# A change to a kernel

A Trainium2 kernel in Tile. Each change is traced through the code before it is run; then its result is given, and at the end why.

## The inputs

From the reference program:

~~~python
D_MODEL = 1024
BATCH = 1
SEQ = 128
DEPTH = 2
DEC_BATCH = 1
DEC_SEQ = 512
PAST_LEN = 128
GRID_W = 64
W_MIX = D_MODEL
W_RET = 3 * D_MODEL // 8
H_RET = 6
DK_RET = W_RET // H_RET
DV_RET = W_RET // H_RET
W_SSD = 3 * D_MODEL // 8
P_SSD = 64
H_SSD = W_SSD // P_SSD
N_SSD = 128
G_SSD = 2
SSD_CONV = 4
CONV_CH = W_SSD + 2 * G_SSD * N_SSD
W_LRU = W_MIX - W_RET - W_SSD
LRU_BLOCKS = 4
LRU_BW = W_LRU // LRU_BLOCKS
LRU_CONV = 4
LRU_C = 8.0
D_FF = ((8 * D_MODEL // 3 + 127) // 128) * 128
FFN_CONV = 3
CHUNK = 64
ROPE_BASE = 10000.0
EPS = 1e-6
IN_DIM = 4 * W_RET + W_SSD + CONV_CH + H_SSD + 2 * W_LRU
kernel_name = "hybrid_ret_ssd_rglru_diffusion_step"
F32 = jnp.float32
~~~

The reference program's inputs, by name, type and shape:

~~~text
x_prompt: float32 [1, 128, 1024]
x_sample: float32 [1, 512, 1024]
c: float32 [1, 1024]
c_ctx: float32 [1024]
state_ret: float32 [1, 2, 2, 6, 64, 64]
state_ssd: float32 [1, 2, 2, 6, 128, 64]
state_lru: float32 [1, 2, 2, 256]
w_ada: float32 [2, 1024, 6144]
b_ada: float32 [2, 6144]
norm1_g: float32 [2, 1024]
norm2_g: float32 [2, 1024]
w_in: float32 [2, 1024, 3334]
ret_decay: float32 [2, 2, 6]
ret_norm_g: float32 [2, 384]
ssd_conv_w: float32 [2, 4, 896]
ssd_conv_b: float32 [2, 896]
ssd_dt_bias: float32 [2, 2, 6]
ssd_a_log: float32 [2, 2, 6]
ssd_d: float32 [2, 6]
ssd_norm_g: float32 [2, 384]
lru_conv_w: float32 [2, 4, 256]
lru_conv_b: float32 [2, 256]
lru_w_a: float32 [2, 2, 4, 64, 64]
lru_b_a: float32 [2, 2, 256]
lru_w_x: float32 [2, 2, 4, 64, 64]
lru_b_x: float32 [2, 2, 256]
lru_lambda: float32 [2, 2, 256]
w_out: float32 [2, 1024, 1024]
ffn_w_up: float32 [2, 1024, 5632]
ffn_conv_w: float32 [2, 3, 5632]
ffn_conv_b: float32 [2, 5632]
ffn_w_down: float32 [2, 2816, 1024]
final_norm_g: float32 [1024]
~~~

## The kernel

This version passes the check below. Parts that the changes do not touch are left out, as marked.

~~~python
import math
from contextlib import ExitStack
import numpy as np
import concourse.bass as bass
import concourse.tile as tile
from concourse import mybir
from concourse._compat import with_exitstack
F32 = mybir.dt.float32
F32R = mybir.dt.float32r
AF = mybir.ActivationFunctionType
ALU = mybir.AluOpType
D = 1024
# ... lines 13 to 24 stand in the diff
def tcol(t):
    return slice(coff(t), coff(t) + 128)
_PSPEC = [
    ("ng", (2, 2, 8)), ("cs", (2, 7, 5)), ("cl", (2, 2, 5)), ("cf", (2, 44, 4)),
# ... lines 29 to 40 left out
class Clock:
    def __init__(self):
        self.t = {k: 0.0 for k in ("PE", "ACT", "DVE", "POOL", "SP", "DMA")}
        self.ready, self.read, self.fin, self.n_pe = {}, {}, 0.0, 0
        self.table, self.cold, self.dep = None, 0.0, 0.0
    def now(self):
        return self.t["PE"]
    def add(self, eng, cost, lat, ins, outs):
        start = max(self.t[eng], self.dep)
        self.dep = 0.0
# ... lines 51 to 67 left out
        fin = start + cost + lat
# ... lines 69 to 74 left out
        self.fin = max(self.fin, fin)
        return fin
    def free(self, n):
        return max([r[0] for r in self.read.get(n, {}).values()] + [self.ready.get(n, (0.0,))[0]])
# ... lines 79 to 86 left out
def tname(x):
    n = getattr(getattr(x, "tensor", x), "name", None)
    return n if n and not n.startswith(SHARED) else None
class Slots:
    def __init__(self, clk, real):
        self.clk, self.real, self.names = clk, real, {}
    def tile(self, shape, dt, tag=None, name=None, bufs=1, **kw):
        if tag is not None:
            kw["tag"] = tag
        t = self.real.tile(shape, dt, name=name, bufs=bufs, **kw)
        if tag is not None:
            L = self.names.setdefault(tag, [])
            L.append(tname(t))
            if len(L) > bufs and L[-1]:
                self.clk.inherit(L[-1], L[-1 - bufs])
        return t
class Engine:
    def __init__(self, clk, real, key):
        self.clk, self.real, self.key = clk, real, key
    def __getattr__(self, fn):
        real = getattr(self.real, fn)
# ... lines 108 to 123 left out
        self.clk.n = n
        c = self.clk
        ns = sum(1 for x in aps[1:] if size(x) == 1 and n > 1)
# ... lines 127 to 132 left out
            tp = kw.get("tile_position")
# ... lines 134 to 170 left out
        c.add(self.key, cost, lat, [x for x in map(tname, ins) if x], [x for x in map(tname, outs) if x])
@with_exitstack
def kernel_body(ctx: ExitStack, tc: tile.TileContext, a: dict, o: dict):
    nc = tc.nc
    clk = Clock()
    PE, ACT, DVE, POOL, SP = (Engine(clk, e, k) for e, k in (
        (nc.tensor, "PE"), (nc.scalar, "ACT"), (nc.vector, "DVE"), (nc.gpsimd, "POOL"), (nc.sync, "SP")))
    const = Slots(clk, ctx.enter_context(tc.tile_pool(name="const", bufs=1)))
    strm = Slots(clk, ctx.enter_context(tc.tile_pool(name="strm", bufs=1)))
    dram = ctx.enter_context(tc.tile_pool(name="dram", bufs=2, space=bass.MemoryType.DRAM))
    ps_mm = ctx.enter_context(tc.tile_pool(name="ps_mm", bufs=2, space=bass.MemoryType.PSUM))
    ps_at = ctx.enter_context(tc.tile_pool(name="ps_at", bufs=4, space=bass.MemoryType.PSUM))
    class Pools:
        def __init__(self):
            self.open = {}
        def enter(self, key, name, side=None):
            cm = tc.tile_pool(name=name, bufs=1, side=side, reuse_waits="tile")
            self.open[key] = (cm, Slots(clk, cm.__enter__()))
        def exit(self, key):
            cm, _ = self.open.pop(key)
            cm.__exit__(None, None, None)
# ... lines 192 to 207 stand in the diff
        freed[kind] += [clk.fin] * n
    def small(n, name, bufs=2):
        return const.tile([128, n], F32, tag=name, name=name, bufs=bufs)
    def f(ap):
        return ap.bitcast(F32)
# ... lines 213 to 216 left out
    threads = []
    class Thread:
        def __init__(self, gen, prio):
            self.gen, self.prio, self.wake = gen, prio, clk.now()
    def spawn(gen, prio=1):
        threads.append(Thread(gen, prio))
    def step(t):
# ... lines 224 to 242 stand in the diff
        n_pe = clk.n_pe
        t_begin, stall[0] = clk.now(), 0.0
        while True:
            run_threads()
# ... lines 247 to 253 left out
            if n > 5000:
                def where(g):
                    r = []
                    while g is not None and g.gi_frame is not None:
                        r.append(f"{g.gi_frame.f_code.co_name}:{g.gi_frame.f_lineno} " + str({k: v for k, v in g.gi_frame.f_locals.items() if k in 't d c'.split() and isinstance(v, int)}))
                        g = g.gi_yieldfrom
                    return " > ".join(r)
                print(where(gen), live)
# ... lines 262 to 309 stand in the diff
            if self.n_split <= i:
# ... lines 311 to 319 stand in the diff
    SP.dma_start(craw, a["cT"])
    cst = const.tile([128, 6, 128], F32, name="cst")
    SP.dma_start(cst, a["cst"])
    x = []
    def load_x(key, src):
        pl.enter("xp", key, side="right")
        x[:] = [pl["xp"].tile([128, D], F32, tag=f"x{t}", name="x") for t in range(5)]
        for t in range(5):
            SP.dma_start(x[t], src[t])
# ... lines 329 to 337 stand in the diff
    epsb = const.tile([128, 1], F32, name="epsb")
    DVE.memset(epsb, EPS)
    h_hi = const.tile([128, 8, NT], F32R, name="h_hi")
    h_lo = const.tile([128, 8, NT], F32R, name="h_lo")
    for hh in (h_hi, h_lo):
        DVE.memset(f(hh[:, :, 128:130]), 0.0)
    def P(name, *idx):
        off, shape = _POFF[name]
        n = int(np.prod(shape[len(idx):]))
        k = 0
        for i, d in zip(idx, shape):
            k = k * d + i
        return par[:, off + k * n: off + (k + 1) * n]
# ... lines 351 to 353 left out
        ACT.activation(e, e, AF.Exp, scale=-1.0)
# ... lines 355 to 373 left out
    def setup():
        spi, spo = small(32, "spi", 1), small(32, "spo", 1)
        o_ret, o_al = _POFF["retd"][0], _POFF["alog"][0]
        DVE.tensor_scalar(spi, par[:, o_ret:o_ret + 32], -1.0, None, ALU.mult)
        yield from softplus(spo, spi, 32)
        DVE.tensor_scalar(lg.rearrange("p a b c -> p (a b c)"), spo[:, 0:24], -1.0, None, ALU.mult)
        DVE.tensor_scalar(lam4, spo[:, 24:32], 4.0, None, ALU.mult)
        DVE.tensor_scalar(lam8, spo[:, 24:32], -8.0, None, ALU.mult)
        for l in range(2):
            for d in range(2):
                DVE.tensor_scalar(e1[:, l, :, :, d], lg[:, l, d, :].rearrange("p (j u) -> p u j", u=2), P("idx", d),
                                  None, ALU.mult)
                DVE.tensor_scalar(e2[:, l, :, d], lg[:, l, d, :], P("idx", 2 + d), None, ALU.mult)
        yield
        ACT.activation(negA, par[:, o_al:o_al + 24], AF.Exp)
        ACT.activation(e1, e1, AF.Exp)
        ACT.activation(e2, e2, AF.Exp)
        ACT.activation(g128, lg, AF.Exp, scale=128.0)
        yield
        DVE.tensor_scalar(negA, negA, -1.0, None, ALU.mult)
        DVE.tensor_scalar(e1, e1, 0.125, None, ALU.mult)
    def fm_piece(ps, w, ks, piece):
        hi, lo = w
        c0, c1 = PIECES[piece]
        for k in ks:
            for w_, h_, first, last in ((hi, h_hi, k == 0, False), (hi, h_lo, False, False), (lo, h_hi, False, k == 7)):
                PE.matmul(ps[:, 190 + c0:190 + c1], w_[:, 128 * k:128 * k + 128], h_[:, k, c0:c1], start=first, stop=last)
    def fm_job(then):
        ps, = yield from get("mm")
        w = ws.take()
        for kp in range(4):
# ... lines 405 to 411 left out
    def consume(then, ps):
        rel_ = lambda: rel("mm")
        yield from then(ps[:, 190:832], rel_)
    def fm_primed(thens):
        wps = []
        while mods.get("h", 0) & 7 != 7:
            yield
        for _ in thens:
            ps, = yield from get("mm")
            w = ws.take()
            for ks in (range(0, 4), range(4, 8)):
                fm_piece(ps, w, ks, 0)
                yield
            wps.append((w, ps))
        while mods["h"] != 31:
            yield
        mods["h"] = 0
        for (w, ps), then in zip(wps, thens):
            for ks in (range(0, 4), range(4, 8)):
                fm_piece(ps, w, ks, 1)
                if ks[0]:
                    ws.done()
                    spawn(consume(then, ps), 0)
                yield
    def can(kind, n=1, keep=0):
        cap = {"mm": 2, "at": 4}[kind]
        return live[kind] + n + keep <= cap and sum(1 for x in freed[kind] if x > clk.now()) <= cap - live[kind] - n
    def bank(spare, keep):
        while not spare:
            if can("mm"):
                p, = yield from get("mm")
                left = [2]
# ... lines 444 to 448 left out
            elif can("at", 1, keep):
                p, = yield from get("at")
                spare.append((p, lambda: rel("at")))
# ... lines 452 to 458 stand in the diff
            back()
        n = 0
        while n < len(ks):
            hi, lo = ws.take()
            m = min(2, len(ks) - n)
            for kk in range(m):
# ... lines 465 to 467 left out
                first, last = n + kk == 0, n + kk == len(ks) - 1
                s = slice(kk * ncol, (kk + 1) * ncol)
                for t in range(5):
# ... lines 471 to 478 left out
                    if t == 4 and kk == m - 1:
                        ws.done()
                    if last or t % 2:
                        yield 1
                yield 1
# ... lines 484 to 539 stand in the diff
            g = pl["gn"].tile([128, 1024], F32, tag=f"gate{st}", name="gate")
            SP.dma_start(g, mods["g", l, r][st:st + 1, :].to_broadcast([128, 1024]))
            res.append(g)
        mods["gate", l, r] = res
    def split(hi, lo, src, eng=None):
        ACT.activation(hi, src, AF.Copy)
# ... lines 546 to 558 stand in the diff
        else:
# ... lines 560 to 584 stand in the diff
                ACT.activation(hi, hf[:, sl, :], AF.Copy)
            else:
                DVE.tensor_copy(hi, hf[:, sl, :])
            clk.dep = clk.fin
            eng = pick(DVE=0.6, POOL=1.22)
            (DVE if eng == "DVE" else POOL).tensor_tensor(lo, hf[:, sl, :], f(hi), ALU.subtract)
            yield
# ... lines 592 to 594 left out
        tmp = pl["gn"].tile([128, 512], F32, tag="gt", name="gt", bufs=2)
        DVE.tensor_tensor(tmp[:, :n], ps, g[:, cols], ALU.mult)
        (DVE if pick(DVE=0.6, POOL=1.22) == "DVE" else POOL).tensor_tensor(x[t][:, cols], x[t][:, cols], tmp[:, :n], ALU.add)
    def conv(dst, ps, w, right, rel_):
        nt = right + 2
        ACT.activation(dst, ps, AF.Identity, scale=w[:, 1:2], bias=w[:, nt:nt + 1])
# ... lines 601 to 606 left out
    SEGS = (slice(0, 128), slice(130, NT))
    def lru(l, c, X, Y, done):
        fb = pl["fb"]
# ... lines 610 to 658 left out
            G = pl["fb"].tile([128, NT], F32, tag=tag, name="G")
# ... lines 660 to 681 left out
        ps, = yield from get("at")
# ... lines 683 to 693 left out
        pt, = yield from get("at")
# ... lines 695 to 703 left out
        dr = dram.tile([60, 128], F32, tag="cTd", name="cTd")
# ... lines 705 to 737 left out
        xs = pl["fb"].tile([128, 384], F32, tag=f"xs{t}", name="xs")
# ... lines 739 to 755 left out
        pp = yield from get("at", 2)
# ... lines 757 to 792 left out
        ps, = yield from get("at")
# ... lines 794 to 824 left out
        rel("tok", 2)
        S["y", t] = y
    def ssd_norm(l, S, t):
# ... lines 828 to 834 stand in the diff
        DVE.reciprocal(ss, ss)
        DVE.tensor_scalar(y, y, ss, None, ALU.mult)
        rel("tok")
    def ssd_fin(l, S, t):
        yt, = yield from get("tok")
        ps, = yield from get("at")
# ... lines 841 to 864 left out
        dst, t2 = yield from get("tok", 2)
# ... lines 866 to 945 left out
    def ret_out(l, R, t):
        qT, kT, v, Dm = R["q", t], R["k", t], R["v", t], R["D"]
        T3 = yield from get("tok", 4)
        pp = yield from get("at", 2)
# ... lines 950 to 955 left out
        A = [t_.rearrange("p (j i) -> p j i", j=3) for t_ in A]
# ... lines 957 to 960 left out
        if t > 0:
            while "chain" not in R:
                yield 1
            pp = yield from get("at", 2)
# ... lines 965 to 981 left out
        if t > 0:
            DVE.tensor_tensor(oo, oo, pa[:, 0:384], ALU.add)
        else:
# ... lines 985 to 991 stand in the diff
        yield
        sq = tmp
        ACT.activation(sq, oo, AF.Square)
# ... lines 995 to 997 left out
        ACT.activation(var, var, AF.Sqrt, scale=1.0 / 64.0, bias=epsb)
# ... lines 999 to 1002 left out
        ps, = yield from get("at")
# ... lines 1004 to 1016 left out
    def job(units, gen_fn):
        jobs.append(gen_fn)
        ws.desc.extend(units)
    def hook(fn):
        def g():
            fn()
            if False:
                yield
        job([], g)
    def wait(cond):
        def g():
            while not cond():
# ... lines 1029 to 1050 stand in the diff
        return h_hi
    def hl_():
        return h_lo
    def mixer_jobs(l):
# ... lines 1055 to 1060 stand in the diff
                Y.append(pl["fba"].tile([128, NT], F32, tag=f"Y{c}", name="Y"))
# ... lines 1062 to 1068 stand in the diff
                yield
                spawn(lru_run(c))
            return then
        def lru_run(c):
            while c > len(st["lru"]):
                yield
# ... lines 1075 to 1085 stand in the diff
                yield from conv(cc, ps, P("cs", l, j), 2, rel_)
                yield
                ACT.activation(cc, cc, AF.Silu)
                yield
# ... lines 1090 to 1096 stand in the diff
            ACT.activation(R["v", t], ps[:, 0:384], AF.Copy)
            ACT.activation(S["dtr"][:, t, :], ps[:, 384:390], AF.Copy)
            yield
            st["v"] = st.get("v", 0) + 1
# ... lines 1101 to 1158 left out
        wait(lambda: "done" in S)
# ... lines 1160 to 1167 left out
        wait(lambda: len(st["lru"]) == 2)
        for c in range(2):
            add_fm(a["wfm"][l, 9 + c], lru_gate_then(Y, c, st))
        wait(lambda: st.get("G") == 2)
# ... lines 1172 to 1197 left out
            yield from ret_out(l, R, t)
        def spawn_ret():
            for t in range(5):
                spawn(ret_run(t))
# ... lines 1202 to 1209 stand in the diff
            def o_then(t, ps, hf=hf):
                add_gated(t, l, 1, slice(512 * hf, 512 * hf + 512), ps)
                if False:
                    yield
            add_sweep([a["wout"][l, hf, u] for u in range(3)], (6, 7, 3, 4, 5), 512, hh_, hl_, o_then)
        def part2():
            us = [ws.take() for _ in range(3)]
            for t in range(5):
# ... lines 1218 to 1220 left out
                for hf in range(2):
                    for k in range(3):
                        hi, lo = us[k]
                        s = slice(512 * hf, 512 * hf + 512)
                        PE.matmul(ps[:, s], h_hi[:, k, tcol(t)], hi[:, s], start=(k == 0), stop=False)
                        PE.matmul(ps[:, s], h_hi[:, k, tcol(t)], lo[:, s], start=False, stop=False)
                        PE.matmul(ps[:, s], h_lo[:, k, tcol(t)], hi[:, s], start=False, stop=(k == 2))
                if t == 4:
# ... lines 1229 to 1234 stand in the diff
            rel("tok", 2)
            freed["tok"].clear()
            pl.exit("fba")
            pl.exit("tok")
        hook(end)
    def lru_gate_then(Y, c, st):
        def then(ps, rel_):
# ... lines 1242 to 1245 left out
    def tile_end(t, ps, l, r, which):
        for hf in range(2):
            add_gated(t, l, r, slice(512 * hf, 512 * hf + 512), ps[:, 512 * hf:512 * hf + 512])
        rel("mm")
        yield
        if which == 0:
            SP.dma_start(x_dram[t], x[t])
# ... lines 1253 to 1264 stand in the diff
                cc = pl["ffn"].tile([128, NT], F32, tag=f"cv{half}", name="cv", bufs=2)
                yield from conv(cc, ps, P("cf", l, 22 * half + j), 1, rel_)
                cur["cv", j, half] = cc
# ... lines 1268 to 1280 left out
        def begin_group(g0, g1):
            def fn():
                tag = "b" if g1 - g0 == 2 else "a"
                cur["act", g0] = [pl["ffn"].tile([128, g1 - g0, NT], F32R, tag=f"{tag}_{nm}", name=nm,
                                                 padded_shape=[128, 2 if tag == "b" else 8, NT]) for nm in ("act_hi", "act_lo")]
            return fn
        def up(g0, g1):
            hook(begin_group(g0, g1))
            j0 = g0
            if g0 == 0:
                job([W(a["wup"][l, 0]), W(a["wup"][l, 22])], lambda: fm_primed([up_then(0, 0, 0), up_then(0, 0, 1)]))
                hook(lambda: load_gate(l, 2))
                j0 = 1
# ... lines 1294 to 1296 left out
        def down(g0, g1):
            for hf in range(2):
                def d_then(t, ps, hf=hf):
                    add_gated(t, l, 2, slice(512 * hf, 512 * hf + 512), ps)
                    if False:
# ... lines 1302 to 1308 stand in the diff
                a_hi, a_lo = cur["act", g0]
                for t in range(5):
                    while ("done", g0 + 1) not in cur:
                        yield 1
                    ps, = yield from get("mm")
                    for hf in range(2):
                        hi, lo = us[hf]
                        s = slice(512 * hf, 512 * hf + 512)
                        for k in range(2):
                            w = slice(512 * k, 512 * k + 512)
                            PE.matmul(ps[:, s], a_hi[:, k, tcol(t)], hi[:, w], start=(k == 0), stop=False)
                            PE.matmul(ps[:, s], a_hi[:, k, tcol(t)], lo[:, w], start=False, stop=False)
                            PE.matmul(ps[:, s], a_lo[:, k, tcol(t)], hi[:, w], start=False, stop=(k == 1))
                    if t == 4:
# ... lines 1323 to 1329 stand in the diff
                up(*GROUPS[-1])
# ... lines 1331 to 1380 stand in the diff
            if l == 1:
                jobs.insert(len(jobs) - 3, None)
        jobs[jobs.index(None)] = None
# ... lines 1384 to 1395 left out
def _layout(inp):
    g = {k: np.asarray(v) for k, v in inp.items()}
    f32 = np.float32
    A = {}
    A["xin"] = np.concatenate([g["x_prompt"][0], g["x_sample"][0]], 0).reshape(5, 128, 1024)
    A["cT"] = np.stack([g["c_ctx"], g["c"][0]], -1).reshape(8, 128, 2).transpose(1, 0, 2)
    A["w_ada"] = g["w_ada"]
    b = g["b_ada"].reshape(2, 3, 4, 1, 512)
# ... lines 1404 to 1409 stand in the diff
    def tmaj(m):
        n = m.shape[-1]
        return m.reshape(2, -1, 2, 128, n).transpose(0, 1, 3, 2, 4).reshape(2, -1, 128, 2 * n)
# ... lines 1413 to 1425 left out
    wl = np.zeros((2, 2, 128, 2, 2, 128), f32)
    for kind, nm in enumerate(("lru_w_a", "lru_w_x")):
# ... lines 1428 to 1434 left out
    ss = g["state_ssd"][0].reshape(2, 2, 2, 3, 128, 64)
# ... lines 1436 to 1442 left out
    def feat(m):
        return np.moveaxis(m.reshape(m.shape[:-1] + (-1, 128)), -1, 0)
# ... lines 1445 to 1466 left out
    tok = np.arange(512)
# ... lines 1468 to 1471 left out
    st = np.stack([-sin, sin], 2).reshape(512, 64)
# ... lines 1473 to 1475 left out
def kernel(**inputs):
# ... lines 1477 to 1479 left out
    A = _layout(inputs)
    arrays, ins, outs = {}, {}, {}
    for name, v in A.items():
        arrays[f"in_{name}"] = v
        ins[name] = nc.dram_tensor(f"in_{name}", v.shape, mybir.dt.from_np(v.dtype), kind="ExternalInput").ap()
    for name, shape in _OUTS.items():
        outs[name] = nc.dram_tensor(f"out_{name}", shape, F32, kind="ExternalOutput").ap()
# ... lines 1487 to 1496 left out
~~~

## The check

Each version is built for the chip and then run in the instruction-level simulator with its race detector on. The run must end, and the outputs must be finite and agree with the reference within bounds. A version can fail by a data race, a semaphore race, a deadlock, NaN or inf, wrong values, a read of memory that it has not written, or a refusal by the build. The simulator fills memory that was never written with NaN and refuses most reads of bytes that still belong to an earlier tile. Tile gives a tile its slot at its first write; tiles of one tag take their slots in the order in which the code first writes them, while other ready work may be reordered; a deadlock over slots is found when the kernel is built.

## Change 1, to the kernel above

~~~diff
--- before.py
+++ after.py
@@ -13,12 +13,14 @@
 NT = 642
 EPS = 1e-6
 GROUPS = ((0, 8), (8, 16), (16, 20), (20, 22))
-NRAW, NSPLIT, LOOK = 4, 3, 2
-NTOK = 34
+NRAW, NSPLIT, LOOK = 2, 3, 2
+NADA, NSTART, CAP = 2, 10, 2
+NTOK = 33
 BACKLOG = 5.0
 SLACK = 1.0
-LOBIAS = 2.0
+LOBIAS = 1.0
 PLAG = 0.0
+PBONUS = 2.0
 PIECES = ((0, 322), (322, 642))
 def coff(t):
     return 0 if t == 0 else 130 + 128 * (t - 1)
@@ -192,16 +194,17 @@
         def __getitem__(self, key):
             return self.open[key][1]
     pl = Pools()
-    live = {"mm": 0, "at": 0, "tok": 0}
-    freed = {"mm": [], "at": [], "tok": []}
+    CAPS = {"mm": (2, 1024), "at": (4, 512), "tok": (NTOK, 384), "xn": (2, D), "hf": (2, D)}
+    live = {k: 0 for k in CAPS}
+    freed = {k: [] for k in CAPS}
     def get(kind, n=1, keep=0):
-        cap, w = {"mm": (2, 1024), "at": (4, 512), "tok": (NTOK, 384)}[kind]
+        cap, w = CAPS[kind]
         while live[kind] + n + keep > cap or sum(1 for x in freed[kind] if x > clk.now()) > cap - live[kind] - n:
-            yield 1
+            yield kind in ("mm", "at")
         live[kind] += n
         for _ in range(max(0, len(freed[kind]) + live[kind] - cap)):
             freed[kind].remove(min(freed[kind]))
-        pool = {"mm": ps_mm, "at": ps_at}.get(kind) or pl["tok"].real
+        pool = {"mm": ps_mm, "at": ps_at}.get(kind) or pl["tok" if kind == "tok" else "gn"].real
         return [pool.tile([128, w], F32, tag=kind, name=kind, bufs=cap) for _ in range(n)]
     def rel(kind, n=1):
         live[kind] -= n
@@ -224,19 +227,22 @@
         clk.fin = 0.0
         try:
             pe = next(t.gen)
-            t.wake = (clk.fin or clk.now() + 0.1) - (0 if pe else SLACK)
+            t.wake = clk.fin - (0 if pe else SLACK) if clk.fin else clk.now() + 0.1
         except StopIteration:
             threads.remove(t)
     def run_threads():
         for prio in (0, 1):
-            for t in [t for t in threads if t.prio == prio]:
-                if t.wake > clk.now():
-                    continue
-                if prio and max(clk.t["DVE"], clk.t["ACT"], clk.t["POOL"] - PLAG) > clk.now() + BACKLOG:
-                    continue
+            while True:
+                ready = [t for t in threads if t.prio <= prio and t.wake <= clk.now()]
+                if not ready:
+                    break
+                t = min(ready, key=lambda t: t.wake - PBONUS * (1 - t.prio))
+                if t.prio and max(clk.t["DVE"], clk.t["ACT"], clk.t["POOL"] - PLAG) > clk.now() + BACKLOG:
+                    break
                 step(t)
             if prio == 0:
                 ws.pump()
+                ada.pump()
     stall = [0.0]
     def run(gen):
         n = 0
@@ -262,48 +268,41 @@
                 for t in threads:
                     print("   ", t.prio, round(t.wake - clk.now(), 2), where(t.gen))
                 raise SystemExit
-            if n:
+            if n and not ada.run():
                 clk.t["PE"] += 0.1
                 stall[0] += 0.1
     def pick(**cost):
         return min(cost, key=lambda e: max(clk.t[e], clk.now() - 1.0) + cost[e])
+    def slot_free(tag, bufs):
+        L = strm.names.get(tag, [])
+        return clk.free(L[-bufs]) if len(L) >= bufs else 0.0
     class Stream:
         def __init__(self):
-            self.desc, self.got = [], {}
-            self.n_dma = self.n_split = self.n_take = self.n_done = self.n_free = 0
-        def slot(self, tag, bufs):
-            L = strm.names.get(tag, [])
-            return clk.free(L[-bufs]) if len(L) >= bufs else 0.0
+            self.desc, self.got, self.on = [], {}, False
+            self.n_dma = self.n_split = self.n_take = self.n_done = 0
         def pump(self, force=False):
-            while True:
-                i = self.n_split
-                if i < self.n_dma and sum(1 for d in self.desc[self.n_take:i] if d[2]) < LOOK:
-                    src, n, split = self.desc[i]
-                    if split and self.live() < NSPLIT and (force or self.slot("wh", NSPLIT) <= clk.now() and clk.free(tname(self.got[i])) <= clk.now() + 0.5):
-                        raw = self.got[i]
-                        hi = strm.tile([128, 1024], F32R, tag="wh", name="wh", bufs=NSPLIT)
-                        lo = strm.tile([128, 1024], F32R, tag="wl", name="wl", bufs=NSPLIT)
-                        ACT.activation(hi[:, :n], raw[:, :n], AF.Copy)
-                        eng = DVE if pick(DVE=n / 960 + LOBIAS, POOL=n / 460) == "DVE" else POOL
-                        eng.tensor_tensor(lo[:, :n], raw[:, :n], f(hi[:, :n]), ALU.subtract)
-                        self.got[i] = (hi, lo)
-                        self.n_split += 1
-                        self.n_free += 1
-                        continue
-                    if not split:
-                        self.n_split += 1
-                        continue
+            while self.on:
+                now, i = clk.now(), self.n_split
+                if i < min(self.n_dma, self.n_take + LOOK, self.n_done + NSPLIT) and (
+                        force or slot_free("wh", NSPLIT) <= now and clk.free(tname(self.got[i])) <= now + 0.5):
+                    raw, n = self.got[i], self.desc[i][1]
+                    hi = strm.tile([128, 1024], F32R, tag="wh", name="wh", bufs=NSPLIT)
+                    lo = strm.tile([128, 1024], F32R, tag="wl", name="wl", bufs=NSPLIT)
+                    ACT.activation(hi[:, :n], raw[:, :n], AF.Copy)
+                    eng = DVE if pick(DVE=n / 960 + LOBIAS, POOL=n / 460) == "DVE" else POOL
+                    eng.tensor_tensor(lo[:, :n], raw[:, :n], f(hi[:, :n]), ALU.subtract)
+                    self.got[i] = (hi, lo)
+                    self.n_split += 1
+                    continue
                 i = self.n_dma
-                if i < len(self.desc) and i < self.n_free + NRAW and (force or self.slot("raw", NRAW) <= clk.now() + 0.5):
-                    src, n, split = self.desc[i]
+                if i < min(len(self.desc), self.n_split + NRAW) and (force or slot_free("raw", NRAW) <= now + 0.5):
+                    src, n = self.desc[i]
                     t = strm.tile([128, 1024], F32, tag="raw", name="raw", bufs=NRAW)
                     SP.dma_start(t[:, :n], src)
                     self.got[i] = t
                     self.n_dma += 1
                     continue
                 return
-        def live(self):
-            return sum(1 for i in range(self.n_done, self.n_split) if self.desc[i][2])
         def take(self):
             i = self.n_take
             self.n_take += 1
@@ -311,9 +310,6 @@
                 self.pump(True)
             return self.got.pop(i)
         def done(self, n=1):
-            for i in range(self.n_done, self.n_done + n):
-                if not self.desc[i][2]:
-                    self.n_free += 1
             self.n_done += n
     ws = Stream()
     craw = const.tile([128, 8, 2], F32, name="craw")
@@ -329,9 +325,7 @@
     x_dram = dram.tile([5, 128, D], F32, tag="xd", name="xd", bufs=1)
     load_x("xp_start", a["xin"])
     par = const.tile([128, NPAR], F32, name="par")
-    SP.dma_start(par, a["par"])
     rope = const.tile([128, 4, 2, 64], F32, name="rope")
-    SP.dma_start(rope, a["rope"])
     ident, Lm, Um, P1, P2, ones = (cst[:, i, :] for i in range(6))
     csil = const.tile([128, 8, 32], F32, name="csil")
     DVE.memset(csil, 0.0)
@@ -452,7 +446,7 @@
             else:
                 yield 1
         return spare.pop(0)
-    def sweep_job(ks, ncol, ah, al, then, ready=None, keep=1):
+    def sweep_job(ks, ncol, ah, al, then, ready=None, keep=2):
         outs, spare = [], []
         def finish(t, ps, back):
             yield from then(t, ps)
@@ -484,56 +478,84 @@
             n += m
         if spare:
             spare[0][1]()
-    ada = {}
     mods = {}
-    def ada_job(l, r, k):
-        if k == 0:
-            rows = const.tile([128, 512], F32, tag="rows", name="rows")
-            SP.dma_start(rows, a["bada"][l, r])
+    class Ada:
+        def __init__(self):
+            self.units = [(l, r, k, hf) for l, r in ((0, 1), (0, 2), (1, 0), (1, 1), (1, 2)) for k in range(8)
+                          for hf in range(2)]
+            self.n_dma = self.n_run = 0
+            self.got, self.busy = [], False
+        def pump(self):
+            while (self.n_dma < min(len(self.units), self.n_run + NADA) and self.n_dma < self.limit
+                   and slot_free("araw", NADA) <= clk.now() + 0.5):
+                l, r, k, hf = self.units[self.n_dma]
+                t = strm.tile([128, 1024], F32, tag="araw", name="araw", bufs=NADA)
+                c = 2048 * r + 1024 * hf
+                SP.dma_start(t, a["w_ada"][l, 128 * k:128 * k + 128, c:c + 1024])
+                self.got.append(t)
+                self.n_dma += 1
+        limit = 0
+        def left(self, due):
+            return max(0, 16 * (1 + ((0, 1), (0, 2), (1, 0), (1, 1), (1, 2)).index(due)) - self.n_run)
+        def run(self):
+            if not self.got or clk.ready[tname(self.got[0])][0] > clk.now():
+                return False
+            l, r, k, hf = self.units[self.n_run]
+            if k == 0 and hf == 0:
+                if self.busy or not can("at", 1, 2):
+                    return False
+                self.busy = True
+                self.rows = const.tile([128, 512], F32, tag="rows", name="rows")
+                SP.dma_start(self.rows, a["bada"][l, r])
+                self.ps, = now_(get("at"))
+            raw = self.got.pop(0)
+            for j in (2 * hf, 2 * hf + 1):
+                PE.matmul(self.ps[32 * j:32 * j + 32, :], csil[:, k, :], raw[:, 512 * (j % 2):512 * (j % 2) + 512],
+                          start=(k == 0), stop=(k == 7), tile_position=(0, 32 * j))
+            self.n_run += 1
+            if k == 7 and hf == 1:
+                spawn(self.finish(l, r, self.ps, self.rows))
+            return True
+        def finish(self, l, r, ps, rows):
+            DVE.tensor_tensor(rows, rows, ps, ALU.add)
+            rel("at")
+            yield 1
+            if r > 0:
+                j0 = 0 if r == 1 else 2
+                dr = dram.tile([2, 1024], F32, tag="grow", name="grow", bufs=4)
+                for jj in range(2):
+                    p = 32 * (j0 + jj)
+                    SP.dma_start(dr[:, 512 * jj:512 * jj + 512], rows[p:p + 2, :])
+                mods["g", l, r] = dr
             pt, = yield from get("at")
-            ada[l, r] = (pt, rows)
-        ps, rows = ada[l, r]
-        raws = [ws.take() for _ in range(2)]
-        for j in range(4):
-            PE.matmul(ps[32 * j:32 * j + 32, :], csil[:, k, :], raws[j // 2][:, 512 * (j % 2):512 * (j % 2) + 512],
-                      start=(k == 0), stop=(k == 7), tile_position=(0, 32 * j))
-        ws.done(2)
-        if k == 7:
-            spawn(ada_fin(l, r, ps, rows))
-    def ada_fin(l, r, ps, rows):
-        DVE.tensor_tensor(rows, rows, ps, ALU.add)
-        rel("at")
-        yield 1
-        if r > 0:
-            j0 = 0 if r == 1 else 2
-            dr = dram.tile([2, 1024], F32, tag="grow", name="grow", bufs=4)
-            for jj in range(2):
-                p = 32 * (j0 + jj)
-                SP.dma_start(dr[:, 512 * jj:512 * jj + 512], rows[p:p + 2, :])
-            mods["g", l, r] = dr
-        pt, = yield from get("at")
-        for q in range(4):
-            PE.transpose(pt[:, 128 * q:128 * q + 128], rows[:, 128 * q:128 * q + 128], ident)
-        yield
-        v = pt.rearrange("p (q j s) -> p q j s", q=4, j=4)
-        def cols(j0, name):
-            m = const.tile([128, 8, 2], F32, tag=name, name=name)
-            for jj in range(2):
-                DVE.tensor_copy(m[:, 4 * jj:4 * jj + 4, :], v[:, :, j0 + jj, 0:2])
-            return m
-        def scale(j0, which):
-            s = cols(j0, f"s{which}")
-            DVE.tensor_scalar(s, s, 1.0, None, ALU.add)
-            DVE.tensor_tensor(s, s, P("ng", l, which).unsqueeze(2).to_broadcast([128, 8, 2]), ALU.mult)
-            mods["s", l, which] = s
-        if r == 0:
-            mods["sh", l, 0] = cols(0, "sh0")
-            scale(2, 0)
-        elif r == 1:
-            mods["sh", l, 1] = cols(2, "sh1")
-        else:
-            scale(0, 1)
-        rel("at")
+            for q in range(4):
+                PE.transpose(pt[:, 128 * q:128 * q + 128], rows[:, 128 * q:128 * q + 128], ident)
+            yield
+            v = pt.rearrange("p (q j s) -> p q j s", q=4, j=4)
+            which = 0 if r == 0 else 1
+            if r < 2:
+                sh = mods["sh", l, which] = const.tile([128, 8, 2], F32, tag=f"sh{which}", name="sh")
+                for jj in range(2):
+                    DVE.tensor_copy(sh[:, 4 * jj:4 * jj + 4, :], v[:, :, 2 * r + jj, 0:2])
+            if r != 1:
+                s = const.tile([128, 8, 2], F32, tag=f"s{which}", name="s")
+                for jj in range(2):
+                    DVE.tensor_scalar(s[:, 4 * jj:4 * jj + 4, :], v[:, :, (2 if r == 0 else 0) + jj, 0:2], 1.0, None, ALU.add)
+                DVE.tensor_tensor(s, s, P("ng", l, which).unsqueeze(2).to_broadcast([128, 8, 2]), ALU.mult)
+                mods["s", l, which] = s
+            rel("at")
+            self.busy = False
+    ada = Ada()
+    def now_(gen):
+        try:
+            next(gen)
+        except StopIteration as e:
+            return e.value
+        raise AssertionError
+    def need(due):
+        while ada.left(due) or ada.busy:
+            if ada.left(due) == 0 or not ada.run():
+                yield 1
     def load_gate(l, r):
         res = []
         for st in range(2):
@@ -546,13 +568,12 @@
         clk.dep = clk.fin
         (eng or DVE).tensor_tensor(lo, src, f(hi), ALU.subtract)
     def rstd(t, junk):
-        ss, r = small(1, "ss", 4), small(1, "rs", 4)
+        ss, r = small(1, "ss", 6), small(1, "rs", 6)
         ACT.activation(junk, x[t], AF.Square, accum_out=ss)
         ACT.activation(ss, ss, AF.Sqrt, scale=1.0 / D, bias=epsb)
         DVE.reciprocal(r, ss)
         return r
-    def norm_front(t, pool):
-        xn = pool.tile([128, D], F32, tag="xn", name="xn", bufs=2)
+    def norm_front(t, xn):
         r = rstd(t, xn)
         if pick(DVE=0.66, ACT=1.04) == "DVE":
             DVE.tensor_scalar(xn, x[t], r, None, ALU.mult)
@@ -560,25 +581,28 @@
             ACT.activation(xn, x[t], AF.Copy, scale=r)
         return xn
     def norm_thread(t, l, which):
-        xn = norm_front(t, pl["gn"])
+        xn, = yield from get("xn")
+        norm_front(t, xn)
         yield 1
         pp = yield from get("at", 2)
         for k in range(8):
             PE.transpose(pp[k // 4][:, 128 * (k % 4):128 * (k % 4) + 128], xn[:, 128 * k:128 * k + 128], ident)
-        yield
-        hf = pl["gn"].tile([128, 8, 128], F32, tag="hf", name="hf", bufs=2)
-        yield from modulate(hf, lambda k: pp[k // 4][:, 128 * (k % 4):128 * (k % 4) + 128], t, l, which, True)
+        rel("xn")
+        yield
+        hf, = yield from get("hf")
+        hf = hf.rearrange("p (k i) -> p k i", k=8)
+        yield from modulate(hf, lambda k: pp[k // 4][:, 128 * (k % 4):128 * (k % 4) + 128], t, l, which)
+        rel("hf")
         mods["h"] = mods.get("h", 0) | 1 << t
-    def modulate(hf, src, t, l, which, psum):
+    def modulate(hf, src, t, l, which):
         s, sh, st = mods["s", l, which], mods["sh", l, which], 0 if t == 0 else 1
         for e in range(2):
             for k in range(4 * e, 4 * e + 4):
-                if pick(DVE=0.32 if psum else 0.26, ACT=0.35) == "ACT":
+                if pick(DVE=0.32, ACT=0.35) == "ACT":
                     ACT.activation(hf[:, k, :], src(k), AF.Identity, scale=s[:, k, st:st + 1], bias=sh[:, k, st:st + 1])
                 else:
                     DVE.tensor_scalar(hf[:, k, :], src(k), s[:, k, st:st + 1], sh[:, k, st:st + 1], ALU.mult, ALU.add)
-            if psum:
-                rel("at")
+            rel("at")
             sl = slice(4 * e, 4 * e + 4)
             hi, lo = h_hi[:, sl, tcol(t)], h_lo[:, sl, tcol(t)]
             if pick(ACT=0.52, DVE=0.34) == "ACT":
@@ -828,7 +852,7 @@
         y, z = S["y", t], S["z", t]
         DVE.tensor_tensor(y, y, z, ALU.mult)
         yield
-        ss = small(1, "yss", 2)
+        ss = small(1, "yss", 6)
         ACT.activation(z, y, AF.Square, accum_out=ss)
         ACT.activation(ss, ss, AF.Sqrt, scale=1.0 / 384.0, bias=epsb)
         yield
@@ -985,7 +1009,7 @@
             DVE.tensor_copy(oo, pa[:, 0:384])
         rel("at")
         rel("tok", 5)
-        mu, var = small(6, "mu", 2), small(6, "var", 2)
+        mu, var = small(6, "mu", 6), small(6, "var", 6)
         DVE.tensor_reduce(mu, o3, mybir.AxisListType.X, ALU.add)
         DVE.tensor_scalar(mu, mu, 1.0 / 64.0, None, ALU.mult)
         DVE.tensor_tensor(o3, o3, per_head(mu, 6), ALU.subtract)
@@ -1029,22 +1053,29 @@
                 yield
         job([], g)
     def W(src):
-        return (src, 1024, True)
-    def ada_units(l, r, k):
-        return [(a["w_ada"][l, 128 * k:128 * k + 128, 2048 * r + 1024 * hf:2048 * r + 1024 * hf + 1024], 1024, False)
-                for hf in range(2)]
-    def add_ada(l, r, k):
-        job(ada_units(l, r, k), lambda: ada_job(l, r, k))
-    backlog = []
+        return (src, 1024)
+    phase = {"n": 0, "due": None}
     def bg():
-        if backlog:
-            add_ada(*backlog.pop(0))
+        if phase["due"] is None:
+            return
+        phase["n"] += 1
+        p, i = phase, phase["n"]
+        def g():
+            while ada.left(p["due"]) > CAP * (p["n"] - i) and ada.run():
+                if False:
+                    yield
+        job([], g)
+    def begin_phase(due):
+        nonlocal phase
+        phase = {"n": 0, "due": due}
+        if due is not None:
+            hook(lambda: setattr(ada, "limit", ada.n_run + ada.left(due)))
     def add_fm(src, then):
         job([W(src)], lambda: fm_job(then))
         bg()
     def add_sweep(srcs, ks, ncol, ah, al, then, **kw):
         ns = [ncol * min(2, len(ks) - 2 * i) for i in range(len(srcs))]
-        job([(s[:, :n], n, True) for s, n in zip(srcs, ns)],
+        job([(s[:, :n], n) for s, n in zip(srcs, ns)],
             lambda: sweep_job(ks, ncol, ah(), al(), then, **kw))
         bg()
     def hh_():
@@ -1055,6 +1086,10 @@
         S, R, X, Y, Gs = {}, {}, [], [], []
         st = {}
         def begin():
+            if l == 0:
+                pl.exit("st")
+                pl.exit("xp")
+                mods["started"] = 8
             pl.enter("tok", f"tok{l}")
             pl.enter("fba", f"fba{l}")
             for c in range(2):
@@ -1062,7 +1097,8 @@
                 X.append(pl["fba"].tile([128, NT], F32, tag=f"A{c}", name="X"))
             R["v"] = None
             S["dtr"] = small(30, "dtr", 1).rearrange("p (t h) -> p t h", t=5)
-        hook(begin)
+        if l:
+            hook(begin)
         def xl_then(c):
             def then(ps, rel_):
                 yield from conv(X[c], ps, P("cl", l, c), 2, rel_)
@@ -1075,11 +1111,13 @@
             yield from lru(l, c, X[c], Y[c], st["lru"])
         def xbc_then(n, j):
             def then(ps, rel_):
-                if "fb" not in pl.open:
-                    while mods["h"] != 0:
+                while "fb" not in pl.open:
+                    if mods["h"] != 0 or l == 0 and mods.get("started") != 8:
                         yield
-                    pl.exit("gn")
-                    pl.exit("xp")
+                        continue
+                    for key in ("st", "gn", "xp"):
+                        if key in pl.open:
+                            pl.exit(key)
                     pl.enter("fb", f"fb{l}")
                 C[n] = pl["fb"].tile([128, NT], F32, tag=f"C{n}", name="C")
                 cc = C[n]
@@ -1090,7 +1128,11 @@
                 st["C"] = st.get("C", 0) + 1
             return then
         C = [None] * 7
-        job([W(a["wfm"][l, 3]), W(a["wfm"][l, 4])], lambda: fm_primed([xbc_then(0, 3), xbc_then(1, 4)]))
+        first = fm_primed if l else start
+        job([W(a["wfm"][l, 3]), W(a["wfm"][l, 4])], lambda: first([xbc_then(0, 3), xbc_then(1, 4)]))
+        if l == 0:
+            hook(begin)
+        begin_phase((l, 2))
         st["lru"] = []
         def v_then(t, ps):
             R["v", t], = yield from get("tok")
@@ -1202,8 +1244,8 @@
         for j in range(3):
             add_fm(a["wfm"][l, 11 + j], g_then(j))
         hook(spawn_ret)
-        while backlog:
-            bg()
+        begin_phase(None)
+        job([], lambda: need((l, 1)))
         hook(lambda: load_gate(l, 1))
         wait(lambda: "fin" in S)
         for hf in range(2):
@@ -1229,6 +1271,7 @@
                     ws.done(3)
                 spawn(tile_end(t, ps, l, 1, 1))
                 yield
+        job([], lambda: need((l, 2)))
         job([W(a["wout2"][l, k]) for k in range(3)], part2)
         def end():
             assert live["tok"] == 2, live
@@ -1253,12 +1296,15 @@
         if which is not None:
             yield from norm_thread(t, l + (1 if which == 0 else 0), which)
         else:
-            y = pl["gn"].tile([128, D], F32, tag="xn", name="yout", bufs=2)
+            y, = yield from get("xn")
             r = rstd(t, y)
             DVE.scalar_tensor_tensor(y, x[t], r, mods["fg"], ALU.mult, ALU.mult)
             SP.dma_start(o["y"][t], y)
+            rel("xn")
     def ffn_jobs(l):
         hook(lambda: pl.enter("ffn", f"ffn{l}"))
+        if l == 0:
+            begin_phase((1, 0))
         cur = {}
         def up_then(j, g0, half):
             def then(ps, rel_):
@@ -1302,7 +1348,7 @@
                         yield
                 add_sweep([a["wdn"][l, hf, u] for u in range(g0 // 2, g1 // 2)], range(g1 - g0), 512,
                           lambda: cur["act", g0][0], lambda: cur["act", g0][1], d_then,
-                          ready=lambda k: ("done", g0 + k) in cur)
+                          ready=lambda k: ("done", g0 + k) in cur, keep=1)
         def down_last(g0):
             def last():
                 us = [ws.take() for _ in range(2)]
@@ -1323,7 +1369,10 @@
                         ws.done(2)
                     spawn(tile_end(t, ps, l, 2, 0 if l == 0 else None))
                     yield
+            if l == 0:
+                job([], lambda: need((1, 0)))
             job([W(a["wdn"][l, hf, g0 // 2]) for hf in range(2)], last)
+            begin_phase(None)
         for g in GROUPS[:-1]:
             up(*g)
             if g == GROUPS[-2]:
@@ -1331,50 +1380,118 @@
             down(*g)
         down_last(GROUPS[-1][0])
         hook(lambda: pl.exit("ffn"))
-    with tc.manual_schedule():
-        ACT.activation(csil[:, :, 0:2], craw, AF.Silu)
-        pl.enter("gn", "gn_start", side="right")
-        pl.enter("st", "st")
-        xT = []
-        def start_norm(t):
-            xn = norm_front(t, pl["st"])
+    def start(thens):
+        st = pl["st"]
+        xT = st.tile([128, 8, NT], F32, name="xT")
+        DVE.memset(xT[:, :, 128:130], 0.0)
+        rows = st.tile([128, 512], F32, name="rows0")
+        SP.dma_start(rows, a["bada0"])
+        raws = []
+        def load():
+            if len(raws) < 16:
+                raws.append(st.tile([128, 1024], F32, tag="ar", name="ar", bufs=NSTART))
+                SP.dma_start(raws[-1], a["wada0"][(len(raws) - 1) // 4, (len(raws) - 1) % 4])
+        for _ in range(4):
+            load()
+        SP.dma_start(par, a["par"])
+        ws.on = True
+        ws.pump()
+        for _ in range(NSTART - 4):
+            load()
+        mods["h"] = 0
+        s, sh = (const.tile([128, 8, 2], F32, tag=nm, name=nm) for nm in ("s0", "sh0"))
+        flags = {"x": 0, "k": 0}
+        def norm(t):
+            xn = st.tile([128, D], F32, tag="xn", name="xn", bufs=5)
+            norm_front(t, xn)
             yield 1
             pp = yield from get("at", 2)
             for k in range(8):
                 PE.transpose(pp[k // 4][:, 128 * (k % 4):128 * (k % 4) + 128], xn[:, 128 * k:128 * k + 128], ident)
             yield
-            hf = pl["st"].tile([128, 8, 128], F32, tag=f"hf{t}", name="hf")
             for e in range(2):
-                (DVE.tensor_copy if e else ACT.copy)(hf[:, 4 * e:4 * e + 4, :].rearrange("p k i -> p (k i)"), pp[e])
-            rel("at", 2)
-            xT.append(hf)
-        def start_all():
-            for t in range(5):
-                yield from start_norm(t)
-            yield from setup()
-        def start():
-            spawn(start_all())
-            for k in range(8):
-                yield from ada_job(0, 0, k)
-                yield
-            while ("s", 0, 0) not in mods or len(xT) < 5:
-                yield
-            for t in range(5):
-                spawn(start_mod(t))
-        def start_mod(t):
-            yield from modulate(xT[t], lambda k: xT[t][:, k, :], t, 0, 0, False)
-            mods["h"] = mods.get("h", 0) | 1 << t
-        job([u for k in range(8) for u in ada_units(0, 0, k)], start)
-        hook(lambda: pl.exit("st"))
+                dst, src = xT[:, 4 * e:4 * e + 4, tcol(t)], pp[e].rearrange("p (k i) -> p k i", k=4)
+                if pick(ACT=0.48, DVE=0.6) == "ACT":
+                    ACT.activation(dst, src, AF.Copy)
+                else:
+                    DVE.tensor_copy(dst, src)
+                rel("at")
+            flags["x"] += 1
+            if flags["x"] == 5:
+                SP.dma_start(rope, a["rope"])
+        def part(q, ps):
+            r = rows[:, 128 * q:128 * q + 128]
+            DVE.tensor_tensor(r, r, ps[:, 128 * q:128 * q + 128], ALU.add)
+            yield 1
+            pt, = yield from get("at")
+            PE.transpose(pt[:, 0:128], r, ident)
+            yield
+            v = pt[:, 0:128].rearrange("p (j s) -> p j s", j=4)
+            ks = slice(2 * q, 2 * q + 2)
+            DVE.tensor_copy(sh[:, ks, :], v[:, 0:2, 0:2])
+            DVE.tensor_scalar(s[:, ks, :], v[:, 2:4, 0:2], 1.0, None, ALU.add)
+            DVE.tensor_tensor(s[:, ks, :], s[:, ks, :], P("ng", 0, 0)[:, ks].unsqueeze(2).to_broadcast([128, 2, 2]), ALU.mult)
+            rel("at")
+            for k in (2 * q, 2 * q + 1):
+                spawn(feat(k), 0)
+        def feat(k):
+            while flags["x"] < 5:
+                yield
+            if True:
+                for st_, seg in enumerate(SEGS):
+                    h, sc, b = xT[:, k, seg], s[:, k, st_:st_ + 1], sh[:, k, st_:st_ + 1]
+                    if pick(DVE=0.46, ACT=0.7) == "DVE":
+                        DVE.tensor_scalar(h, h, sc, b, ALU.mult, ALU.add)
+                    else:
+                        ACT.activation(h, h, AF.Identity, scale=sc, bias=b)
+                if pick(ACT=0.63, DVE=0.4) == "ACT":
+                    ACT.activation(h_hi[:, k, :], xT[:, k, :], AF.Copy)
+                else:
+                    DVE.tensor_copy(h_hi[:, k, :], xT[:, k, :])
+                clk.dep = clk.fin
+                eng = DVE if pick(DVE=0.74, POOL=1.5) == "DVE" else POOL
+                eng.tensor_tensor(h_lo[:, k, :], xT[:, k, :], f(h_hi[:, k, :]), ALU.subtract)
+                yield 1
+                flags["k"] += 1
+        for t in range(5):
+            spawn(norm(t), 0)
+        ps, = yield from get("at")
+        wps, u, k = [], 0, 0
+        while k < 8:
+            if u < 16 and clk.ready[tname(raws[u])][0] <= clk.now():
+                q, kp = u // 4, u % 4
+                for kk in range(2):
+                    for j in range(4):
+                        PE.matmul(ps[32 * j:32 * j + 32, 128 * q:128 * q + 128], csil[:, 2 * kp + kk, :],
+                                  raws[u][:, 512 * kk + 128 * j:512 * kk + 128 * j + 128], start=(kp == 0 and kk == 0),
+                                  stop=(kp == 3 and kk == 1), tile_position=(0, 32 * j))
+                u += 1
+                load()
+                if kp == 3:
+                    spawn(part(q, ps), 0)
+            elif flags["k"] > k:
+                if k == 0:
+                    for _ in thens:
+                        p, = yield from get("mm")
+                        wps.append((ws.take(), p))
+                for w, p in wps:
+                    for piece in range(2):
+                        fm_piece(p, w, (k,), piece)
+                k += 1
+            yield 1
+        ws.done(2)
+        rel("at")
+        for (w, p), then in zip(wps, thens):
+            spawn(consume(then, p), 0)
+        spawn(setup())
+    with tc.manual_schedule():
+        ACT.activation(csil[:, :, 0:2], craw, AF.Silu)
+        pl.enter("st", "st", side="right")
         for l in range(2):
-            if l == 0:
-                backlog = [(0, 1, k) for k in range(8)] + [(0, 2, k) for k in range(8)]
             mixer_jobs(l)
-            if l == 0:
-                backlog = [(1, r, k) for r in range(3) for k in range(8)]
             if l == 1:
                 def fin_load():
-                    fg = pl["gn"].tile([128, D], F32, tag="hf", name="fg", bufs=2)
+                    fg, = now_(get("hf"))
                     SP.dma_start(fg, a["fng"].to_broadcast([128, D]))
                     mods["fg"] = fg
             ffn_jobs(l)
@@ -1404,6 +1521,10 @@
     ba = np.zeros((2, 3, 4, 32, 512), f32)
     ba[:, :, :, 0:2, :] = b
     A["bada"] = ba.reshape(2, 3, 128, 512)
+    A["wada0"] = g["w_ada"][0, :, 0:2048].reshape(4, 2, 128, 2, 4, 256).transpose(4, 0, 2, 1, 3, 5).reshape(4, 4, 128, 1024)
+    b0 = np.zeros((2, 2, 32, 4, 128), f32)
+    b0[:, :, 0:2] = g["b_ada"][0, 0:2048].reshape(2, 4, 2, 128).transpose(0, 2, 1, 3)[:, :, None]
+    A["bada0"] = b0.reshape(128, 512)
     w = g["w_in"]
     def fmaj(m):
         return m.reshape(2, 8, 128, -1, 128).transpose(0, 3, 2, 1, 4).reshape(2, -1, 128, 1024)
~~~

### Trace

1. Hunks in diff order.
- Constants: NRAW 4→2, NTOK 34→33, LOBIAS 2.0→1.0, new NADA, NSTART, CAP and PBONUS.
- `get`: gains kinds "xn" and "hf", from pool `gn`.
- `run_threads`: picks the smallest wake time, with `PBONUS` taken off for prio 0. `run` calls `ada.run()` on stalls.
- `Stream`: loses unsplit units and gains `on`.
- `par` and `rope` DMAs move into `start`. Sweep `keep` goes 1→2.
- Class `Ada`: tags `araw` and `rows`, one "at" bank, `busy`, `limit`.
- `small` buffer counts for ss, rs, yss, mu and var become 6.
- Norm threads use `get`/`rel`. `bg`, `begin_phase` and `need` replace `backlog`.
- `begin`, `xbc_then`: new pool exits for l=0.
- `start`: pool `st` now on the right, with new contents (xT, rows0, ar, xn), new first projection.
- `_layout`: new `wada0` and `bada0`.

2. Weight layout. `wada0` reshapes rows as kp(4), kk(2), p(128) and columns as c(2), q(4), 256, then stores (q, kp, p, kk, c, 256). The free index is 512·kk+256·c+i. The matmul reads `512 * kk + 128 * j`, so j=2c+i//128, with `csil[:, 2 * kp + kk, :]` on rows 128·(2kp+kk). For q=3, j=1 the columns are 768+128=896, which is feature chunk 7, matching `ks = slice(2 * q, 2 * q + 2)`. j 0,1 is shift and 2,3 is scale; in `Ada`, r=0 also takes scale from j=2,3. `b0` puts (c,i) at partition 32·(2c+i)+s and q at column 128q. Consistent.

3. PSUM in `start`. Four groups q share one bank, each with `start=(kp == 0 and kk == 0)`. The Trainium skill's PSUM page says such a first matmul clears bits for the whole bank in its quadrants, not data. Does q=1 spoil q=0? u runs 0..15 and q=u//4, so q=0 takes its stop at u=3 before u=4 starts. Only closed groups lose bits. DVE's read of q=0 against PE's write of q=1 shares a bank; Tile serializes same-bank pairs of engines.

4. `fm_piece(p, w, (k,), piece)`: piece 0 covers columns 190..512 and piece 1 covers 512..832, so each lies in its own bank. start falls at k=0 and stop at k=7 with lo. The two `p` are separate "mm" tiles. Two groups are never open in one bank.

5. Is `h_hi[:, k]` written before it is read? `flags["k"] > k` counts completed feats, not which ones. A feat emits all its writes in one step and increments in the next, at wake = fin. If feat 0 polls just before `flags["x"]` reaches 5 and feat 2 just after, feat 0 wakes at now+0.1 and feat 2 at its fin. The picker takes the smaller wake, so feat 0 emits before feat 2 counts. Across parts, part q+1 could overtake part q only if both queued for an "at" bank. A part follows four 512 KiB loads behind the five x loads, and four parts need at most one bank each. With norms finished, ps plus three parts is 4. Overtaking needs norms late by several microseconds, so it remains a small residual.

6. xT gap: `DVE.memset(xT[:, :, 128:130], 0.0)`. SEGS skip 128:130, so the copy to `h_hi[:, k, :]` keeps zeros there. Norms fill the other columns, and feats wait for `flags["x"] < 5` to end.

7. `ar` slots: 10 loads first, then one per unit. The 11th tile is written after unit 0's matmuls are issued, and the 16th after unit 5's. Each reuses a tile whose readers are already in the PE queue, so no cycle forms.

8. Stream bounds. A raw DMA needs i < n_split+2, so tile i-2 has its split issued. A split needs i < n_done+3, so tile i-3 has its matmuls issued. `part2` takes three: the third needs n_split = n_done+3, which is allowed. `start` takes two, then calls `ws.done(2)`. `ws.on = True` precedes both takes.

9. `Ada.run`. `can("at", 1, 2)` tests a stronger bound than `get("at")`, so `now_` cannot reach its AssertionError. `busy` holds until finish ends, so the single `rows` buffer serves one (l,r) at a time. limit = n_run+left: 32, 48, then 80. `need((0, 1))` may find (0,2) half done: left is 0 and busy is True, so it yields, and `if n and not ada.run()` drives the remaining units up to 32. It ends.

10. Modulation order. `load_gate(l, 1)` follows `need((l, 1))`; `part2`, whose norms use s1 and sh1, follows `need((l, 2))`; l=0's last down follows `need((1, 0))`. s0/sh0 are rewritten in l=0's FFN, after all feats. DRAM tag `grow` has 4 buffers for four gate rows.

11. Pools. `st` is entered after `xp`, both on the right; `begin` exits `st` then `xp`, last in first out. Could `fb` open early? `xbc_then` loops while `mods.get("started") != 8`, set after those exits. Every st reader has been issued: k reaches 8 only with eight feats counted. `begin` also makes X and `S["dtr"]` before any xl or v job.

12. Space at start: st is 20544+2048+40960+20480=84032; xp 20480; strm 40960 (10 buffers of 4 KiB, as before); h_hi and h_lo 41088. That is 186560, plus roughly 12 KB of printed constants and parameters, against about 212992. Later phases gain around half a KiB of small tiles; the mixer loses 1536 in tok.

13. xn and hf. A thread waiting for hf holds two "at" banks, but an hf holder already has its banks and finishes through `rel("hf")`. `fin_load` calls `now_(get("hf"))` after the l=1 norms that used hf, so live is 0 and the freed times are past. It then keeps one slot to the end, while `yout` uses only xn.

14. `keep=2` and NTOK=33. A sweep needs five banks: four from two "mm" tiles plus one "at". With Ada holding one, 1+1+2=4 passes. Whether 33 tok slots cover the peak depends on unprinted retention and SSD lines.

15. lam and e1 readers come after several further projections, and setup has the earlier wake. The exact first readers are not printed.

16. Weighing. No printed line shows a certain fault. The riskiest new access is PE's read of `h_hi[:, k]` behind a counter; feat's single-step emission and smallest-wake choice cover it, with part overtaking left as a small risk. The tok reduction is the other unknown. The forecast is a pass.

Verdict before the run: it passes the check (chance of passing: 79 in 100).

### Result

The version passed the check.

## Why change 1 passed

A near version deadlocked:

~~~text
DeadlockException: Deadlock detected!
Tile xn_163 (needed by I-166, InstActivation from kernel.py::111) is waiting for a slot of tag 'xn' (without tag= or offset=, a tile's tag is its name) of pool 'st' (bufs=2); all of that tag's slots are held by xn_149, xn_156.
Tile at_200 (needed by I-205, InstMatmult from kernel.py::111) is waiting for a slot of tag 'at' (without tag= or offset=, a tile's tag is its name) of pool 'ps_at' (bufs=4); all of that tag's slots are held by at_141, at_177, at_178, at_199.
[cut]
~~~

From that version to this one (the hunks that bear on the fault; 4 others are left out):

~~~diff
--- before.py
+++ after.py
@@ -573,6 +574,5 @@
         DVE.reciprocal(r, ss)
         return r
-    def norm_front(t, pool):
-        xn = pool.tile([128, D], F32, tag="xn", name="xn", bufs=2)
+    def norm_front(t, xn):
         r = rstd(t, xn)
         if pick(DVE=0.66, ACT=1.04) == "DVE":
@@ -1398,5 +1403,6 @@
         flags = {"x": 0, "k": 0}
         def norm(t):
-            xn = norm_front(t, st)
+            xn = st.tile([128, D], F32, tag="xn", name="xn", bufs=5)
+            norm_front(t, xn)
             yield 1
             pp = yield from get("at", 2)
~~~

The place most easily broken is the start phase: five `norm` threads each fill an `xn` before earlier ones are transposed, because each does `yield 1` between `norm_front` and its transposes. `xn = st.tile([128, D], F32, tag="xn", name="xn", bufs=5)` gives every thread its own slot, so no first write of `xn` waits for a reader issued later.

The near version's `norm_front(t, st)` allocated with `bufs=2`. Its message shows a later `xn`, xn_163, needed by activation I-166, waiting while xn_149 and xn_156 hold both slots of pool 'st'. Matmul I-205 waits for an "at" bank held by at_141, at_177, at_178 and at_199. Likely I-205 is a transpose, and ACT copies that would empty its banks stand behind I-166. The Trainium skill's PSUM page calls ScalarE's queue strict FIFO. The message is cut and does not show the whole cycle, including why both older `xn` tiles stay held. The deciding rule, slots taken at first write in written order, is the stated check; it deadlocks here because `with tc.manual_schedule():` also keeps each engine in written order, so later ACT copies cannot pass the blocked fill.

In `norm_thread`, `get("xn")` waits for `rel("xn")`, called after the transposes are written; that guards the later norms likewise. No run shown fails there.

On a chip. No chip run of this version is shown, and a pass in the simulator leaves that open.

The trace in hindsight. The forecast was right. The deciding protection was missed: step 12 counted `xn` only as 20480 bytes (5 × 4096, correct), and no step asked whether five threads could block on its slots. Step 13 did examine the `get` slots of `gn`, not those of `st`. The pass settles, for the simulated schedule, step 5's part overtaking and step 14's doubt about 33 tok slots. Steps 14 and 15 rested on unprinted lines; step 5 on estimated timing. Recounted: 84032 + 20480 + 40960 + 41088 = 186560, and step 9's limits 32, 48, 80 hold.

To carry over. When threads yield between filling a tile and issuing its readers, count how many can fill one tag before the first reader is issued, and compare that with `bufs`. Check also whether the reader's bank is freed by work queued behind the blocked fill.
